# A change to a kernel

A Trainium2 kernel in raw Bass. Each change is traced through the code before it is run; then its result is given, and at the end why.

## The inputs

From the reference program:

~~~python
D_MODEL = 1024
BATCH = 1
SEQ = 512
DEPTH = 1
DEC_BATCH = 8
DEC_SEQ = 1
PAST_LEN = 4096
PAGE_SIZE = 128
CHUNK_A = 128
A_WIDTH = D_MODEL
A_HEADS = 8
A_HEAD_DIM = A_WIDTH // A_HEADS
B_HEADS = 4
B_KEY_DIM = D_MODEL // 2
B_VAL_DIM = D_MODEL
B_HK = B_KEY_DIM // B_HEADS
B_HV = B_VAL_DIM // B_HEADS
GATE_RANK = 16
GATE_NORMALIZER = 16.0
CHUNK_B = 64
N_MEM = 256
C_HEADS = 4
C_WIDTH = D_MODEL
C_HD = C_WIDTH // C_HEADS
N_BRANCH = 3
EPS = 1e-6
IN_SIZES = (A_WIDTH, A_WIDTH, A_WIDTH, B_KEY_DIM, B_KEY_DIM, B_VAL_DIM, GATE_RANK,
            B_VAL_DIM, C_WIDTH, C_WIDTH, N_BRANCH * D_MODEL)
IN_COLS = sum(IN_SIZES)
kernel_name = "gated_parallel_gmlp_gla_memxattn_step"
_drawn_inputs = setup_inputs
def setup_inputs(seed: int = 0) -> dict:
    key = jax.random.key(seed)
    ks = jax.random.split(key, 24)
    f32 = jnp.float32
    nrm = lambda k, shape, sc: jax.random.normal(k, shape, f32) * sc
    return {
        "x_prompt": nrm(ks[0], (BATCH, SEQ, D_MODEL), 1.0),
        "x_sample": nrm(ks[1], (DEC_BATCH, DEC_SEQ, D_MODEL), 1.0),
        "state_gla": nrm(ks[2], (DEPTH, DEC_BATCH, B_HEADS, B_HK, B_HV), 0.5),
        "cache_mem_k": nrm(ks[3], (DEPTH, DEC_BATCH, N_MEM, C_HEADS, C_HD), 1.0),
        "cache_mem_v": nrm(ks[4], (DEPTH, DEC_BATCH, N_MEM, C_HEADS, C_HD), 1.0),
        "mem_prompt": nrm(ks[5], (BATCH, N_MEM, D_MODEL), 1.0),
        "g_norm": 1.0 + nrm(ks[6], (DEPTH, D_MODEL), 0.05),
        "w_in": nrm(ks[7], (DEPTH, D_MODEL, IN_COLS), D_MODEL ** -0.5),
        "b_gate": nrm(ks[8], (DEPTH, N_BRANCH * D_MODEL), 0.1),
        "w_s": nrm(ks[9], (DEPTH, A_HEADS, CHUNK_A, CHUNK_A), CHUNK_A ** -0.5),
        "b_s": 1.0 + nrm(ks[10], (DEPTH, A_HEADS, CHUNK_A), 0.1),
        "ln_v_g": 1.0 + nrm(ks[11], (DEPTH, A_WIDTH), 0.05),
        "ln_v_b": nrm(ks[12], (DEPTH, A_WIDTH), 0.05),
        "w_g_up": nrm(ks[13], (DEPTH, GATE_RANK, B_KEY_DIM), GATE_RANK ** -0.5),
        "b_g": nrm(ks[14], (DEPTH, B_KEY_DIM), 0.1),
        "gn_g": 1.0 + nrm(ks[15], (DEPTH, B_HV), 0.05),
        "g_mem": 1.0 + nrm(ks[16], (DEPTH, D_MODEL), 0.05),
        "w_mem_kv": nrm(ks[17], (DEPTH, D_MODEL, 2 * C_WIDTH), D_MODEL ** -0.5),
        "w_branch": nrm(ks[18], (DEPTH, N_BRANCH, A_WIDTH, D_MODEL), A_WIDTH ** -0.5),
        "w_out": nrm(ks[19], (DEPTH, D_MODEL, D_MODEL), D_MODEL ** -0.5),
        "g_final": 1.0 + nrm(ks[20], (D_MODEL,), 0.05),
    }
def setup_inputs(seed=0):
    import zlib
    import numpy as np
    out = dict(_drawn_inputs(seed))
    spreads = {}
    factors = {'b_gate': 3.911, 'b_s': 2.957, 'gn_g': 4.042, 'cache_mem_k': 3.839, 'cache_mem_v': 3.033}
    for name, (base, spread) in spreads.items():
        noise = np.random.default_rng([zlib.crc32(name.encode()), seed]).standard_normal(out[name].shape)
        drawn = base * np.exp(spread * noise) if base else spread * noise
        out[name] = __import__('jax').numpy.asarray(drawn.astype(out[name].dtype))
    for name, factor in factors.items():
        out[name] = (out[name] * factor).astype(out[name].dtype)
    return out
~~~

## The kernel

This version passes the check below. Parts that the changes do not touch are left out, as marked.

~~~python
from contextlib import ExitStack
import concourse.bass as bass
from concourse import mybir
ALU = mybir.AluOpType
ACT = mybir.ActivationFunctionType
F32 = mybir.dt.float32
F32R = mybir.dt.float32r
AX_X = mybir.AxisListType.X
P = 128
D = 1024
KT = D // P
T = 512
NT = T // P
B = 8
TT = T + B
HALF = TT // 2
# ... lines 17 to 32 left out
O_BZ = O_GD + RANK
O_CQ = O_BZ + D
O_CZ = O_CQ + D
O_GA = O_CZ + D
O_GB = O_GA + D
O_GC = O_GB + D
NAMES = ["QK", "K", "V", "BV", "BZ", "CQ", "GB", "AZ", "PB", "AV", "AU", "GA", "PA", "CZ", "GC", "PC", "OUT"]
# ... lines 40 to 46 stand in the diff
HALVED = ("BV", "AV")
BEHIND = [NAMES[BLK[n] + 1] for n in HALVED]
IRREGULAR = {"QK", "K", "V", "BZ", "CQ", "GB", "AZ", "PB", "AV", "AU", "GA", "PA", "CZ", "GC"}
def first(name):
    return KT * BLK[name]
def wait(eng, sem, value):
    if isinstance(value, int) and value <= 0:
# ... lines 54 to 62 left out
def bass_gated_parallel_step(nc, x_prompt, x_sample, state_gla, cache_mem_k, cache_mem_v,
# ... lines 64 to 68 left out
    scr_qT = nc.dram_tensor("scr_qT", [P, KT, T], F32, kind="Internal").ap()
# ... lines 70 to 80 left out
    with ExitStack() as ctx:
        def sb(name, shape, dt=F32):
            return ctx.enter_context(nc.sbuf_tensor(name, shape, dt))
# ... lines 84 to 94 left out
        def sem(name):
            if name not in sems:
                sems[name] = ctx.enter_context(nc.semaphore(name))
            return sems[name]
        h_hi = sb("h_hi", [P, KT, TT], F32R)
        h_lo = sb("h_lo", [P, KT, TT], F32R)
        x_hi = sb("x_hi", [P, KT, TT], F32R)
        x_lo = sb("x_lo", [P, KT, TT], F32R)
        gate = sb("gate", [P, KT, TT])
# ... lines 104 to 119 left out
        stok = sb("stok", [B, D])
        ident = sb("ident", [P, P])
        tri = sb("tri", [P, 2, P])
        prm = sb("prm", [P, 42])
        gn1, gm1, bg1, gnc = prm[:, 0:KT], prm[:, KT:2 * KT], prm[:, 2 * KT:5 * KT], prm[:, 5 * KT:42]
        small = sb("small", [P, 96])
        qsT = sb("qsT", [P, KT, B])
        hs = sb("hs", [P, KT, B])
# ... lines 128 to 130 left out
        ssq, rstd = small[:, 0:8], small[:, 8:16]
        cols = small[:, 16:24].rearrange("p (h c) -> p h c", c=2)
# ... lines 133 to 140 left out
        eps_col = small[:, 70:71]
# ... lines 142 to 162 left out
        junk, junk_v = tok_flat[:, 0:D], tok_flat[:, D:2 * D]
# ... lines 164 to 172 left out
        mtmp = piece(work, 3 * D, (TT,))
# ... lines 174 to 182 left out
        x0_in = piece(mz_flat, 0, (NT, D))
# ... lines 184 to 192 left out
        q_raw = piece(work, 0, (2, T))
# ... lines 194 to 201 left out
        mm = ctx.enter_context(nc.psum_tensor("mm", [P, 2, 2, 512], F32))
        p45 = ctx.enter_context(nc.psum_tensor("p45", [P, 2, 512], F32))
        p67 = ctx.enter_context(nc.psum_tensor("p67", [P, 2, 512], F32))
        o_bank = [mm[:, n // 2, n % 2, :] for n in range(4)]
        p45_8 = p45[:, :, :].rearrange("p a (b c) -> p (a b) c", c=P)
        p67_8 = p67[:, :, :].rearrange("p a (b c) -> p (a b) c", c=P)
        p45_4 = p45[:, :, :].rearrange("p a (b c) -> p (a b) c", c=256)
        p67_4 = p67[:, :, :].rearrange("p a (b c) -> p (a b) c", c=256)
        prm_rows = stage[0:42, 1, 0:P]
        prm_bank = p67[:, 1, 384:426]
        def x_bank(u):
            return (p45, p67)[u // 2 % 2][:, u % 2, 0:HX]
        w_loaded = [sem("w_loaded0"), sem("w_loaded1")]
        hi_ready = sem("hi_ready")
        split_done = sem("split_done")
        prod_done = sem("prod_done")
        evac_done = sem("evac_done")
        tr_done = sem("tr_done")
        tr_used = sem("tr_used")
        stage_used = sem("stage_used")
        spilled = {n: [sem(f"{n}_spilled0"), sem(f"{n}_spilled1")] for n in ("K", "CQ")}
        ring_states = B // 4
        ring_keys = ring_states + B * MT // 4
        row_v = [B // 2, B // 2, 0]
        block = ctx.enter_context(nc.Block())
# ... lines 227 to 234 stand in the diff
            for name in NAMES:
                def body(it, g):
                    for s in range(2):
                        wait(sp, split_done, g + 2 * s - 2)
                        src = source[name][:, bass.ds(it * 512 + 256 * s, 256)]
                        sp.dma_start(raw[:, s], src.rearrange("(k p) c -> p k c", p=P)).then_inc(w_loaded[s], 16)
                if name == "QK":
                    body(1, 4)
                else:
                    with sp.Fori(0, 2) as it:
                        body(it, it * 4 + first(name))
            for i in range(2):
                n = i + 2
                sp.wait_ge(sem("y_full"), i + 1)
                sp.dma_start(y_prompt[0, n * P:(n + 1) * P, :], tok[:, n, :]).then_inc(sem("y_stored"), 16)
            sp.wait_ge(sem("y_full"), 3)
            sp.dma_start(y_sample.rearrange("b t d -> (b t) d"), stok[:, :]).then_inc(sem("y_stored"), 16)
            sp.wait_ge(sem("y_low"), 1)
            sp.wait_ge(sem("y_full"), 4)
            sp.dma_start(y_prompt[0, 0:P, :], tok[:, 0, :]).then_inc(sem("y_stored"), 16)
            sp.wait_ge(sem("y_low"), 2)
            sp.dma_start(y_prompt[0, P:2 * P, 0:512], tok[:, 1, 0:512]).then_inc(sem("y_stored"), 16)
            sp.wait_ge(sem("y_full"), 5)
            sp.dma_start(y_prompt[0, P:2 * P, 512:D], tok[:, 1, 512:D]).then_inc(sem("y_stored"), 16)
            sp.wait_ge(sem("kv_stored"), 32)
            sp.wait_ge(sem("st_stored"), 16)
            sp.wait_ge(sem("vns_stored"), 16)
            sp.wait_ge(sem("y_stored"), 16 * 6)
        @block.gpsimd
        def _(pool):
            steps = [0]
            def link(*instructions):
                for ins in instructions:
                    ins.then_inc(sem("pool_link"), 1)
                steps[0] += len(instructions)
                pool.wait_ge(sem("pool_link"), steps[0])
            link(pool.memset(ident[:, :], 0.0), pool.memset(tri[:, :, :], TRI))
            pool.affine_select(out=ident[:, :], in_=ident[:, :], compare_op=ALU.not_equal, fill=1.0, base=0,
                               pattern=[[-1, P]], channel_multiplier=1).then_inc(sem("ident_ready"), 1)
            link(*[pool.affine_select(out=tri[:, a, :], in_=tri[:, a, :], compare_op=ALU.is_ge, fill=0.0, base=0,
                                      pattern=[[1, P]], channel_multiplier=-1) for a in range(2)])
            pool.memset(tri[0:SUB, 0, SUB:P], 0.0).then_inc(sem("tri_ready"), 1)
            pool.wait_ge(sem("x_rs"), 3)
            with nc.allow_non_contiguous_dma(reason="a row's first column and sixteen columns of a weight"):
                pool.dma_start(gd_raw[:, :, :], win[:, O_GD:O_GD + P].rearrange("(k p) c -> p k c", p=P)).then_inc(sem("params_loaded"), 16)
                pool.dma_start(w00[:, :], w_s[0, :, 0, 0:1].rearrange("h o -> o h").broadcast_to([P, AH])).then_inc(sem("params_loaded"), 16)
# ... lines 281 to 291 left out
            pool.dma_start(scr_v, stok[:, :]).then_inc(sem("vs_stored"), 16)
            for j in range(KT):
                pool.wait_ge(evac_done, first("CQ") + j + 1)
                pool.dma_start(scr_qT[:, j, :], stage[:, j % 2, 0:T]).then_inc(spilled["CQ"][j % 2], 16)
            def load_state(b):
                pool.dma_start(s_in[:, b % 4], state_gla[0, b].rearrange("h k v -> k h v")).then_inc(sem(f"ring_loaded{b % 4}"), 16)
            def load_sample_v(b):
                pool.dma_start(v_bc[b % 2], scr_v[b:b + 1, :].broadcast_to([P, D])).then_inc(sem(f"row_loaded{b % 2}"), 16)
# ... lines 300 to 328 left out
            def load_q(b):
                pool.dma_start(q_bc[:, b % 3], scr_q[b:b + 1, :].broadcast_to([P, D])).then_inc(sem(f"row_loaded{b % 3}"), 16)
# ... lines 331 to 342 left out
            pool.dma_start(lng, ln_v_g[0:1, :].broadcast_to([P, D])).then_inc(sem("a_loaded"), 16)
            pool.dma_start(lnb, ln_v_b[0:1, :].broadcast_to([P, D])).then_inc(sem("a_loaded"), 16)
            pool.dma_start(bs_bc.rearrange("p h t -> p (h t)"), b_s.rearrange("l h t -> l (h t)").broadcast_to([P, D])).then_inc(sem("a_loaded"), 16)
# ... lines 346 to 352 left out
            pool.dma_start(vn_sample.rearrange("l b t h c -> (l b t) (h c)"), stok[:, :]).then_inc(sem("vns_stored"), 16)
# ... lines 354 to 379 left out
            pool.dma_start(x_in, x_prompt[0].rearrange("(n p) d -> p n d", p=P)).then_inc(sem("end_loaded"), 16)
            pool.dma_start(gf_bc, g_final.rearrange("(a d) -> a d", a=1).broadcast_to([P, D])).then_inc(sem("end_loaded"), 16)
# ... lines 382 to 384 left out
            pool.dma_start(xs_in, x_sample.rearrange("b t d -> (b t) d")).then_inc(sem("end_loaded"), 16)
        @block.scalar
        def _(act):
            A = nc.scalar.activation
            steps = [0]
            def link(*instructions):
                for ins in instructions:
                    ins.then_inc(sem("act_link"), 1)
                steps[0] += len(instructions)
                act.wait_ge(sem("act_link"), steps[0])
            def hi(t, j, pair_loads, paired=False):
# ... lines 396 to 399 left out
                A(w_hi[:, j], raw[:, j // 2, :, (j % 2) * P:(j % 2 + 1) * P], ACT.Copy).then_inc(hi_ready, 1)
            def square(rows, out, col):
                n = rows.shape[0]
                return A(out, rows, ACT.Square, accum_out=ssq[0:n, col:col + 1])
            def mem_squares():
                act.wait_ge(sem("mem_loaded"), 16)
                link(square(mem_in[:, 0, :], junk, 5))
                act.wait_ge(sem("x_sq"), 3)
                A(rstd[:, 5:5 + MT], ssq[:, 5:5 + MT], ACT.Sqrt, scale=1.0 / D, bias=eps_col[:, :]).then_inc(sem("rt_x"), 1)
# ... lines 409 to 455 stand in the diff
                if k == 3:
                    evac_first(2)
            evac_first(3)
            def evac_values(it, j, g):
                if j % 2 == 0:
                    return
                act.wait_ge(prod_done, g + j + 1)
                cs = slice((4 * it + j - 1) * P, (4 * it + j + 1) * P)
                for n in range(MT):
                    A(tok[:, 2 + n, cs], mm[:, j // 2, n, 0:2 * P], ACT.Copy).then_inc(evac_done, 1)
            def evac_halves(name, it, j, g):
                if j % 2 == 0:
                    return
                f = ACT.Gelu_apprx_tanh if name == "AV" else ACT.Copy
                act.wait_ge(prod_done, g + j)
                wait(act, tr_done, it * 4 + j + (TR[name] - 1))
                A(stage[:, 0, 0:TT - 256], mm[:, 0, 0, 0:TT - 256], f)
                A(stage[:, 1, 0:TT - 256], mm[:, 1, 0, 0:TT - 256], f).then_inc(evac_done, 1)
                act.wait_ge(prod_done, g + j + 1)
                cs = bass.ds((it * 4 + j - 1) * P, 2 * P)
                A(tok[:, 0, cs], mm[:, 0, 1, 0:2 * P], f)
                A(tok[:, 1, cs], mm[:, 1, 1, 0:2 * P], f).then_inc(evac_done, 1)
            def evac(name, it, j, g):
# ... lines 479 to 487 left out
                src = mm[:, j % 2, :, 0:HALF]
# ... lines 489 to 503 left out
                if name == "K":
                    ins = A(stage[:, j % 2, 0:MEM], mm[:, j % 2, 0, 0:MEM], ACT.Copy)
                elif name in ("PB", "PA", "PC", "OUT"):
                    ins = A(st, src, ACT.Copy)
                elif name == "CQ":
                    A(qsT[:, c, :], mm[:, j % 2, 1, HALF - B:HALF], ACT.Copy).then_inc(sem("qs_ready"), 1)
                    ins = A(st, src, ACT.Copy)
                elif name == "QK":
                    if c >= X_T:
# ... lines 513 to 524 left out
            def hooks(name, c):
# ... lines 526 to 530 left out
                if name == "K" and c == 0:
                    act.wait_ge(sem("params_loaded"), 32)
                    A(gd_hi[:, :, :], gd_raw[:, :, :], ACT.Copy).then_inc(sem("gd_hi_ready"), 1)
                if name == "V" and c == 0:
                    act.wait_ge(sem("gd_ones"), 1)
                    act.wait_ge(sem("gd_done"), 1)
                    A(gdT[0:RANK, :].rearrange("p (a b) -> p a b", a=2), p67[0:RANK, :, 0:HALF], ACT.Copy).then_inc(sem("gdT_ready"), 1)
# ... lines 538 to 547 left out
                if name == "AZ" and c == 6:
                    act.wait_ge(sem("obs_full"), 2)
                    A(x_hi[:, :, T:TT], mz[:, :, T:TT], ACT.Copy).then_inc(sem("obs_hi"), 1)
# ... lines 551 to 554 left out
                if name == "GA":
                    act.wait_ge(sem("mix_ready"), c + 1)
                    A(x_hi[:, c, :], t1[:, c, :], ACT.Copy).then_inc(sem("mix_hi"), 1)
                u = KT * (BLK[name] - BLK["CZ"]) + c
                if 0 <= u < 16:
# ... lines 560 to 568 left out
                    if u == KT - 1:
                        act.wait_ge(sem("ocz_ready"), 1)
                        A(x_hi[:, :, T:TT], t1[:, :, T:TT], ACT.Copy).then_inc(sem("oc_hi"), 1)
# ... lines 572 to 629 left out
            def ln_root(n):
                rows = P if n < NT else B
# ... lines 632 to 763 left out
        def _(pe):
            MM, TRP = nc.tensor.matmul, nc.tensor.transpose
# ... lines 766 to 836 left out
                        pe.wait_ge(sem("xT_lo"), min(X_M, X_M + k - 3))
# ... lines 838 to 949 left out
            def mix(h):
# ... lines 951 to 958 left out
                TRP(p67[:, h % 2, 0:B], stok[:, h * P:(h + 1) * P], ident[0:B, 0:B]).then_inc(sem("mix_done"), 1)
# ... lines 960 to 1015 left out
            def out_columns(j, k):
                hi, lo = out_weight(j, k, w_hi, w_lo)
                ins = None
                for wp, xp in ((hi, h_lo), (lo, h_hi), (hi, h_hi)):
                    last = ins is not None and xp is h_hi and wp is hi
                    ins = MM(o_bank[j % 4][:, 0:TT - 256], wp, xp[:, k, 256:TT], start=(k == 0 and xp is h_lo),
                             stop=(k == KT - 1 and last))
                return ins
            def out_turn(j):
# ... lines 1025 to 1027 left out
                for n in range(2):
                    TRP(p45[:, j % 2, n * P:(n + 1) * P], stage[:, j % 2, n * P:(n + 1) * P], ident[:, :])
                TRP(p67[0:B, j % 2, 0:P], stage[:, j % 2, 256:TT - 256], ident[:, :]).then_inc(tr_done, 1)
            def out_rows(n, half):
                g, ts = 2 * n + half, slice(n * P, (n + 1) * P)
                pe.wait_ge(evac_done, first("OUT") + 5 + g)
                for k in range(KT):
                    hi, lo = (w_hi[:, :, k, :], w_lo[:, :, k, :]) if half == 0 else (x_hi[:, k, 0:512], x_lo[:, k, 0:512])
                    MM(o_bank[g], h_lo[:, k, ts], hi, start=(k == 0), stop=False)
                    MM(o_bank[g], h_hi[:, k, ts], lo, start=False, stop=False)
                    ins = MM(o_bank[g], h_hi[:, k, ts], hi, start=False, stop=(k == KT - 1))
                ins.then_inc(prod_done, 1)
            def out_project():
# ... lines 1041 to 1061 left out
                        out_turn(j - 2)
                out_rows(0, 0)
                out_turn(6)
                out_turn(7)
                out_rows(0, 1)
                out_rows(1, 0)
# ... lines 1068 to 1074 stand in the diff
                ins.then_inc(sem("xT_done"), 1)
            def first_half(j, a):
                c0, c1, u0 = (0, HX, X_A) if a == 0 else (HX, TT, X_B)
                pe.wait_ge(split_done, j + 1)
                if a == 1:
                    pe.wait_ge(sem("first_evac"), j + 1)
                for k in range(KT):
                    if j == 0:
                        pe.wait_ge(sem("xT_lo"), u0 + k + 1)
# ... lines 1084 to 1108 stand in the diff
            for name in NAMES[:-1]:
                if name == "V":
                    pe.wait_ge(sem("xT_lo"), X_M)
                    pe.wait_ge(sem("gd_split"), 1)
                    for k in range(KT):
                        for wp, xp in ((gd_hi, h_lo), (gd_lo, h_hi), (gd_hi, h_hi)):
                            for a in range(2):
                                ins = MM(p67[:, a, 0:HALF], wp[:, k, :], xp[:, k, a * HALF:(a + 1) * HALF],
                                         start=(k == 0 and xp is h_lo), stop=(k == KT - 1 and wp is gd_hi and xp is h_hi))
# ... lines 1118 to 1124 left out
                def body(it, g):
                    for j in range(4):
# ... lines 1127 to 1130 left out
                        elif name != "QK" or g + j >= X_T:
# ... lines 1132 to 1141 left out
        def _(dve):
            V = nc.vector
            steps = [0]
            def link(ins):
                steps[0] += 1
                ins.then_inc(sem("dve_link"), 1)
                dve.wait_ge(sem("dve_link"), steps[0])
            def f32(x):
                return x.bitcast(F32)
            def lo(t, j):
# ... lines 1152 to 1154 left out
                V.tensor_tensor(w_lo[:, j], raw[:, j // 2, :, (j % 2) * P:(j % 2 + 1) * P], f32(w_hi[:, j]),
                                ALU.subtract).then_inc(split_done, 1)
            def post(name, it, j, g):
                c = it * 4 + j
                cs = bass.ds(c * P, P)
                if name in TR:
# ... lines 1161 to 1164 left out
                    else:
                        V.tensor_copy(stok[:, cs], p67[0:B, j % 2, 0:P]).then_inc(sem("stok_in"), 1)
                        V.tensor_copy(tok[:, 2:4, cs], src[:, 0:2, :]).then_inc(tr_used, 1)
                if name in ST:
# ... lines 1169 to 1171 left out
                    if name == "AU":
                        V.tensor_tensor(t1[:, c, :], t1[:, c, :], s, ALU.mult).then_inc(stage_used, 1)
                    if name == "PB":
                        V.tensor_tensor(mz[:, c, :], gate[:, c, :], s, ALU.mult).then_inc(stage_used, 1)
                    if name in ("PA", "PC"):
                        g2 = gate[:, row, :].rearrange("p o t -> p (o t)")
                        m2 = mz[:, row, :].rearrange("p o t -> p (o t)")
                        V.tensor_tensor(g2, g2, s, ALU.mult).then_inc(stage_used, 1)
                        dve.wait_ge(stage_used, c + (ST[name] + 1))
                        V.tensor_tensor(m2, m2, g2, ALU.add).then_inc(sem("merged"), 1)
                    if name == "PC":
                        dve.wait_ge(sem("m_hi"), c + 1)
                        V.tensor_tensor(h_lo[:, row, :], mz[:, row, :], f32(h_hi[:, row, :]), ALU.subtract).then_inc(sem("m_lo"), 1)
            def hooks(name, c):
                if name == "QK" and c == 1:
# ... lines 1187 to 1193 stand in the diff
                if name == "QK" and 3 <= c <= 6:
                    dve.wait_ge(sem("prm_ready"), 1)
                    for k in (2 * c - 6, 2 * c - 5):
                        dve.wait_ge(sem("memT_hi"), k + 1)
                        V.scalar_tensor_tensor(out=x_lo[:, k, 0:MEM], in0=x_bank(X_M + k), scalar=gm1[:, k:k + 1],
                                               in1=f32(x_hi[:, k, 0:MEM]), op0=ALU.mult, op1=ALU.subtract).then_inc(sem("memT_lo"), 1)
                if name == "K" and c == 0:
                    dve.wait_ge(sem("gd_hi_ready"), 1)
                    V.tensor_tensor(gd_lo[:, :, :], gd_raw[:, :, :], f32(gd_hi[:, :, :]), ALU.subtract).then_inc(sem("gd_split"), 1)
                q = KT * (BLK[name] - BLK["BZ"]) + c
                if 4 <= q <= 20:
                    n, step = divmod(q - 4, 4)
                    if step == 0:
                        if n >= 1:
                            dve.wait_ge(sem("o_rt"), n)
                            V.reciprocal(rden[:, 0:BH], rstd[:, 0:BH]).then_inc(sem("o_rs"), 1)
# ... lines 1210 to 1227 left out
                if name == "AZ" and c == 6:
                    dve.wait_ge(sem("so_rt"), 1)
                    V.reciprocal(rden[:, 0:1], rstd[:, 0:1]).then_inc(sem("so_rs"), 1)
                    dve.wait_ge(sem("onsT_done"), 1)
                    for a in range(2):
                        m = mz[:, a:KT:2, T:TT]
                        o = p45[:, 0, a * P:(a + 1) * P].rearrange("p (h c) -> p h c", c=32)[:, :, 0:B]
                        V.scalar_tensor_tensor(out=m, in0=o, scalar=gnc[:, a:a + 1], in1=m,
                                               op0=ALU.mult, op1=ALU.mult).then_inc(sem("obs_full"), 1)
                    dve.wait_ge(sem("obs_hi"), 1)
                    V.tensor_tensor(x_lo[:, :, T:TT], mz[:, :, T:TT], f32(x_hi[:, :, T:TT]), ALU.subtract).then_inc(sem("obs_ready"), 1)
                if name == "PB" and c == 1:
                    dve.wait_ge(sem("dq_T"), 1)
                    V.tensor_copy(work[0:B, 2048:2048 + D].rearrange("p (a b) -> p a b", a=2), p67[0:B, :, :]).then_inc(sem("dq_ready"), 1)
                if name == "AV" and c >= 1:
                    decode_scores(range(max(0, 2 * c - 3), 2 * c - 1))
                if name == "AU":
                    if c == 6:
                        dve.wait_ge(sem("wsT_done"), 1)
                        dve.wait_ge(sem("st_stored"), 16)
                        V.scalar_tensor_tensor(out=wsT, in0=p45_8, scalar=1.0 / TRI, in1=tri[:, 1:2, :].broadcast_to([P, AH, P]),
                                               op0=ALU.mult, op1=ALU.mult).then_inc(sem("wsT_ready"), 1)
# ... lines 1250 to 1268 left out
                if name == "CZ" and c == 0:
                    att_lo(0)
                    dve.wait_ge(sem("docs_done"), 1)
                    V.tensor_copy(ocs[:, :, :], p67[:, 0, 0:KT * B].rearrange("p (k b) -> p k b", b=B)).then_inc(sem("ocs_ready"), 1)
                u = KT * (BLK[name] - BLK["CZ"]) + c
                if 0 <= u < 16:
# ... lines 1275 to 1279 left out
                    if step == 1:
                        dve.wait_ge(sem("apT_hi"), h + 1)
                        V.tensor_tensor(pT_lo[:, :, :], p67[:, :, :], f32(pT_hi[:, :, :]), ALU.subtract).then_inc(sem("apT_lo"), 1)
                    if step == 2:
# ... lines 1284 to 1286 left out
                        V.tensor_tensor(tc, p45[:, :, :], tc, ALU.mult).then_inc(sem("oc_full"), 1)
                        n_hi = h + 1 if h < 2 else h + 2
                        dve.wait_ge(sem("oc_hi"), n_hi)
                        V.tensor_tensor(x_lo[:, 2 * h:2 * h + 2, 0:T], tc, f32(x_hi[:, 2 * h:2 * h + 2, 0:T]), ALU.subtract).then_inc(sem("oc_lo"), 1)
                    if u == KT - 1:
                        dve.wait_ge(evac_done, first("CZ") + KT)
                        V.tensor_tensor(t1[:, :, T:TT], t1[:, :, T:TT], ocs[:, :, :], ALU.mult).then_inc(sem("ocz_ready"), 1)
                        dve.wait_ge(sem("oc_hi"), 3)
                        V.tensor_tensor(x_lo[:, :, T:TT], t1[:, :, T:TT], f32(x_hi[:, :, T:TT]), ALU.subtract).then_inc(sem("oc_lo"), 1)
            def gla_gates(n):
                dve.wait_ge(sem("zln"), n + 1)
                V.scalar_tensor_tensor(out=gl, in0=p67[:, 0, :], scalar=0.0, in1=gl, op0=ALU.min,
                                       op1=ALU.subtract).then_inc(sem("gl_ready"), 1)
            def gla_ops(n):
# ... lines 1301 to 1310 left out
                V.tensor_tensor(e5, k[:, :, 0:SUB], e5, ALU.mult).then_inc(sem("ops_ready"), 1)
                dve.wait_ge(sem("exps"), 5 * n + 5)
                V.scalar_tensor_tensor(out=eB, in0=q, scalar=Q_SCALE, in1=eB, op0=ALU.mult, op1=ALU.mult).then_inc(sem("ops_ready"), 1)
# ... lines 1314 to 1341 left out
            def sample_prepare():
# ... lines 1343 to 1348 left out
                V.scalar_tensor_tensor(out=egs, in0=p67[:, 0, 0:BH * B].rearrange("p (h b) -> p h b", b=B), scalar=0.0,
                                       in1=zs, op0=ALU.min, op1=ALU.subtract).then_inc(sem("szg"), 1)
            def sample_state(b):
# ... lines 1352 to 1358 left out
                for h in range(BH):
                    V.tensor_scalar(tmp_kv[:, h, :], v_bc[b % 2][:, h * BV:(h + 1) * BV], ksT[:, h, b:b + 1], None, ALU.mult).then_inc(sem("tmp_kv"), 1)
                dve.wait_ge(sem(f"ring_loaded{s}"), 16 * (b // 4 + 1))
                for h in range(BH):
                    dve.wait_ge(sem("tmp_kv"), BH * b + h + 1)
                    V.scalar_tensor_tensor(out=s_in[:, s, h, :], in0=s_in[:, s, h, :], scalar=egs[:, h, b:b + 1],
                                           in1=tmp_kv[:, h, :], op0=ALU.mult, op1=ALU.add).then_inc(sem("ss_ready"), 1)
            def layer_norm(n):
                rows, r = (tok[:, n, :], P) if n < NT else (stok[:, :], B)
# ... lines 1368 to 1375 left out
                V.tensor_scalar(rows, rows, mv[0:r, 0:1], lrst[0:r, :], ALU.subtract, ALU.mult).then_inc(sem("ln_norm"), 1)
                if n == NT:
# ... lines 1378 to 1380 left out
                    V.tensor_tensor(rows, rows, lnb[0:B, :], ALU.add).then_inc(sem("vns_ready"), 1)
            def mix(h):
# ... lines 1383 to 1389 left out
                V.tensor_tensor(t1[:, h, :], t1[:, h, :], mtmp, ALU.mult).then_inc(sem("mix_ready"), 1)
                dve.wait_ge(sem("mix_hi"), h + 1)
                V.tensor_tensor(x_lo[:, h, :], t1[:, h, :], f32(x_hi[:, h, :]), ALU.subtract).then_inc(sem("mix_lo"), 1)
# ... lines 1393 to 1402 left out
            def decode_softmax():
# ... lines 1404 to 1406 left out
                V.tensor_scalar(dstat[0:n, 1:2], dstat[0:n, 0:1], -C_SCALE, None, ALU.mult).then_inc(sem("dmx"), 1)
                dve.wait_ge(sem("dexp"), 1)
                link(V.reciprocal(dstat[0:n, 3:4], dstat[0:n, 2:3]))
                V.tensor_scalar(p32, p32, dstat[0:n, 3:4], None, ALU.mult).then_inc(sem("dp_ready"), 1)
            def att_lo(h):
                for n, (dst, src, top) in enumerate(((x_lo[:, 2 * h:2 * h + 2, 0:T], q_raw, x_hi[:, 2 * h:2 * h + 2, 0:T]),
                                                     (k_lo[:, :, :], k_raw, k_hi[:, :, :]), (v_lo[:, :, :], v_raw, v_hi[:, :, :]))):
                    dve.wait_ge(sem("ap_hi"), 3 * h + n + 1)
                    V.tensor_tensor(dst, src, f32(top), ALU.subtract).then_inc(sem("ap_lo"), 1)
            def att_soft(h):
                dve.wait_ge(sem("asc_done"), h + 1)
                link(V.tensor_reduce(mx, p45_4, AX_X, ALU.max))
                V.tensor_scalar(nmx, mx, -C_SCALE, None, ALU.mult).then_inc(sem("anmx"), 1)
                dve.wait_ge(sem("aexp"), NT * (h + 1))
                link(V.reciprocal(rden, den))
                for n in range(NT):
                    V.tensor_scalar(prob[:, n, :], prob[:, n, :], rden[:, n:n + 1], None, ALU.mult).then_inc(sem("ap_ready"), 1)
            def out_lo(j):
                dve.wait_ge(hi_ready, first("OUT") + j + 1)
                src = raw[:, j % 4 // 2, :, (j % 2) * P:(j % 2 + 1) * P]
                cs = slice((j - 4) * P, (j - 3) * P)
                dst, top = (w_lo[:, j], w_hi[:, j]) if j < 4 else (x_lo[:, :, cs], x_hi[:, :, cs])
                V.tensor_tensor(dst, src, f32(top), ALU.subtract).then_inc(split_done, 1)
            def out_place(j):
                dve.wait_ge(tr_done, KT * len(TR) + j + 1)
                cs = slice(j * P, (j + 1) * P)
                V.tensor_tensor(tok[:, 2:4, cs], p45[:, j % 2, 0:256].rearrange("p (n c) -> p n c", c=P), x_in[:, 2:4, cs],
                                ALU.add).then_inc(tr_used, 1)
                V.tensor_tensor(stok[:, cs], p67[0:B, j % 2, 0:P], xs_in[:, cs], ALU.add).then_inc(tr_used, 1)
            def out_add(n, half):
                g, cs = 2 * n + half, slice(512 * half, 512 * half + 512)
                dve.wait_ge(prod_done, first("OUT") + KT + g + 1)
                V.tensor_tensor(tok[:, n, cs], o_bank[g], x_in[:, n, cs], ALU.add).then_inc(sem("o_added"), 1)
            def out_scale(n, squared):
                dve.wait_ge(sem("o_sq"), squared)
                V.tensor_scalar(obias[:, n, :], osq[:, n, 0:1], 1.0 / D, EPS, ALU.mult, ALU.add).then_inc(sem("o_scaled"), 1)
                V.tensor_tensor(tok[:, n, 0:512], tok[:, n, 0:512], gf_bc[:, 0:512], ALU.mult).then_inc(sem("o_scaled"), 1)
            def out_root(rows, col, scaled):
                r = rows.shape[0]
                dve.wait_ge(sem("y_rt"), scaled)
                V.reciprocal(o_inv[0:r, col:col + 1], rstd[0:r, col:col + 1]).then_inc(sem("y_rs"), 1)
                dve.wait_ge(sem("y_rs"), scaled)
            def out_finish(rows, col, scaled):
                r = rows.shape[0]
                out_root(rows, col, scaled)
                V.scalar_tensor_tensor(out=rows, in0=rows, scalar=o_inv[0:r, col:col + 1], in1=gf_bc[0:r, :],
                                       op0=ALU.mult, op1=ALU.mult).then_inc(sem("y_full"), 1)
            def out_last(n, scaled):
                out_root(tok[:, n, :], n, scaled)
                V.scalar_tensor_tensor(out=tok[:, n, 512:D], in0=tok[:, n, 512:D], scalar=o_inv[:, n:n + 1], in1=gf_bc[:, 512:D],
                                       op0=ALU.mult, op1=ALU.mult).then_inc(sem("y_full"), 1)
            def out_stage():
# ... lines 1459 to 1466 left out
                out_finish(stok[:, :], NT, 3)
                out_add(0, 1)
                out_last(0, 4)
                out_add(1, 0)
                out_scale(1, 6)
                out_add(1, 1)
# ... lines 1473 to 1523 stand in the diff
                if name == "BV":
                    dve.wait_ge(sem("kv_stored"), 32)
                    dve.wait_ge(sem("kv_stored"), 32)
                if name == "AV":
                    for s in range(4):
                        dve.wait_ge(sem(f"ss_stored{s}"), 16 * B // 4)
                def body(it, g):
                    for j in range(4):
                        if name != "QK" or g + j + 2 >= X_T:
# ... lines 1533 to 1542 left out
_INS = ['x_prompt', 'x_sample', 'state_gla', 'cache_mem_k', 'cache_mem_v', 'mem_prompt', 'g_norm', 'w_in',
# ... lines 1544 to 1565 left out
~~~

## The check

Each version is built for the chip and then run in the instruction-level simulator with its race detector on. The run must end, and the outputs must be finite and agree with the reference within bounds. A version can fail by a data race, a semaphore race, a deadlock, NaN or inf, wrong values, a read of memory that it has not written, or a refusal by the build. The simulator fills memory that was never written with NaN and refuses most reads of bytes that still belong to an earlier tile. The race detector takes semaphore waits and drains, with what follows from them, as order. Queue order serves between TensorE's matmuls and transposes, except in the row-tile case below; on another engine it does not order a compute instruction's write after an earlier compute instruction's read, whatever the distance. It also counts as data races, when nothing orders them, two engines on one PSUM bank and 32-partition quadrant, reads included; two matmuls from different row tiles of one tiling mode into one bank and quadrant; and two Pool instructions in which different Q7 cores both read or both write the same 16 partitions, the cores being counted from each operand's start partition. A wait on an engine's compute instruction covers its earlier compute instructions. Most reads of SBUF or PSUM bytes last written under another tensor's name are refused, padding included.

## Change 1, to the kernel above

~~~diff
--- before.py
+++ after.py
@@ -40,7 +40,7 @@
 BLK = {n: i for i, n in enumerate(NAMES)}
 NTILES = KT * len(NAMES)
 HX = 2 * P
-X_S, X_A, X_B, X_M = 0, 1, 1 + KT, 1 + 2 * KT
+X_A, X_S, X_B, X_M = 0, KT, 1 + KT, 1 + 2 * KT
 X_T = 4
 TR = {n: KT * i for i, n in enumerate(["K", "BV", "AV"])}
 ST = {n: KT * i for i, n in enumerate(["PB", "AU", "PA", "PC"])}
@@ -227,8 +227,12 @@
         @block.sync
         def _(sp):
             for a in range(2):
-                x_src = x_prompt[0, a * HX:(a + 1) * HX, :].rearrange("(n p) d -> p n d", p=P)
-                sp.dma_start(x0_in[:, 2 * a:2 * a + 2, :], x_src).then_inc(sem(f"x_loaded{a}"), 16)
+                if a == 0:
+                    for n in range(2):
+                        sp.dma_start(x0_in[:, n, :], x_prompt[0, n * P:(n + 1) * P, :]).then_inc(sem(f"x_loaded{n}"), 16)
+                else:
+                    x_src = x_prompt[0, HX:T, :].rearrange("(n p) d -> p n d", p=P)
+                    sp.dma_start(x0_in[:, 2:4, :], x_src).then_inc(sem("x_loaded2"), 16)
                 w_src = source["QK"][:, a * 256:(a + 1) * 256]
                 sp.dma_start(raw[:, a], w_src.rearrange("(k p) c -> p k c", p=P)).then_inc(w_loaded[a], 16)
             sp.dma_start(mem_in, mem_prompt[0].rearrange("(n p) d -> p n d", p=P)).then_inc(sem("mem_loaded"), 16)
@@ -409,47 +413,46 @@
             def mem_hi_part(k):
                 act.wait_ge(sem("memT_done"), k + 1)
                 A(x_hi[:, k, 0:MEM], x_bank(X_M + k), ACT.Copy, scale=gm1[:, k:k + 1]).then_inc(sem("memT_hi"), 1)
-            def x_roots(a):
-                act.wait_ge(sem("x_sq"), a + 1)
-                A(rstd[:, 2 * a:2 * a + 2], ssq[:, 2 * a:2 * a + 2], ACT.Sqrt, scale=1.0 / D,
-                  bias=eps_col[:, :]).then_inc(sem("rt_x"), 1)
             def x_hi_part(u):
-                k, c0 = (u - X_A, 0) if u < X_B else (u - X_B, HX)
+                k, c0 = (u - X_A, 0) if u < X_S else (u - X_B, HX)
                 act.wait_ge(sem("xT_done"), u + 1)
                 A(h_hi[:, k, c0:c0 + HX], x_bank(u), ACT.Copy, scale=gn1[:, k:k + 1]).then_inc(sem("xT_hi"), 1)
             def evac_first(j):
                 act.wait_ge(sem("first_done"), j + 1)
                 A(t1[:, j, 0:HX], mm[:, j % 2, j // 2, 0:HX], ACT.Copy).then_inc(sem("first_evac"), 1)
-            act.dma_start(stok[:, :], x_sample.rearrange("b t d -> (b t) d")).then_inc(sem("start_loaded"), 16)
             for at, src in ((0, g_norm), (KT, g_mem), (2 * KT, b_gate), (5 * KT, gn_g)):
                 rows = src[0].rearrange("(k p) -> k p", p=P)
                 act.dma_start(prm_rows[at:at + rows.shape[0], :], rows).then_inc(sem("start_loaded"), 16)
+            act.dma_start(stok[:, :], x_sample.rearrange("b t d -> (b t) d")).then_inc(sem("start_loaded"), 16)
             act.wait_ge(sem("eps_ready"), 1)
             link(A(lstd, eps_col, ACT.Sqrt))
-            act.wait_ge(sem("start_loaded"), 80)
-            link(square(stok[:, :], junk[0:B, :], NT))
-            A(rstd[0:B, NT:NT + 1], ssq[0:B, NT:NT + 1], ACT.Sqrt, scale=1.0 / D, bias=eps_col[0:B, :]).then_inc(sem("rt_x"), 1)
+            act.wait_ge(sem("x_loaded0"), 16)
+            link(square(x0_in[:, 0, :], junk, 0))
+            A(rstd[:, 0:1], ssq[:, 0:1], ACT.Sqrt, scale=1.0 / D, bias=eps_col[:, :]).then_inc(sem("rt_x"), 1)
+            act.wait_ge(sem("x_rs"), 1)
+            A(x0_in[:, 0, :], x0_in[:, 0, :], ACT.Copy, scale=rstd[:, 0:1]).then_inc(sem("x_n_act"), 1)
+            act.wait_ge(sem("x_sq"), 1)
+            A(rstd[:, 1:2], ssq[:, 1:2], ACT.Sqrt, scale=1.0 / D, bias=eps_col[:, :]).then_inc(sem("rt_x"), 1)
             act.wait_ge(sem("prm_T"), 1)
             A(prm[:, :], prm_bank, ACT.Copy).then_inc(sem("prm_ready"), 1)
-            act.wait_ge(sem("x_loaded0"), 16)
-            link(square(x0_in[:, 0, :], junk, 0))
-            x_roots(0)
-            act.wait_ge(sem("xsT_full"), 1)
-            A(h_hi[:, :, T:TT], hs[:, :, :], ACT.Copy).then_inc(sem("xT_hi"), 1)
-            act.wait_ge(sem("x_rs"), 2)
-            A(x0_in[:, 1, 512:D], x0_in[:, 1, 512:D], ACT.Copy, scale=rstd[:, 1:2]).then_inc(sem("x_n_act"), 1)
             act.wait_ge(sem("prm_ready"), 1)
             for k in range(KT):
                 x_hi_part(X_A + k)
                 if k == 1:
                     hi(0, 0, 16)
             hi(1, 1, 16)
-            act.wait_ge(sem("x_loaded1"), 16)
+            act.wait_ge(sem("x_loaded2"), 16)
             link(square(x0_in[:, 2, :], junk, 2))
             hi(2, 2, 16)
-            x_roots(1)
+            act.wait_ge(sem("x_sq"), 2)
+            A(rstd[:, 2:4], ssq[:, 2:4], ACT.Sqrt, scale=1.0 / D, bias=eps_col[:, :]).then_inc(sem("rt_x"), 1)
+            act.wait_ge(sem("start_loaded"), 80)
+            link(square(stok[:, :], junk[0:B, :], NT))
+            A(rstd[0:B, NT:NT + 1], ssq[0:B, NT:NT + 1], ACT.Sqrt, scale=1.0 / D, bias=eps_col[0:B, :]).then_inc(sem("rt_x"), 1)
             hi(3, 3, 16)
             evac_first(0)
+            act.wait_ge(sem("xsT_full"), 1)
+            A(h_hi[:, :, T:TT], hs[:, :, :], ACT.Copy).then_inc(sem("xT_hi"), 1)
             evac_first(1)
             for k in range(KT):
                 x_hi_part(X_B + k)
@@ -1068,7 +1071,7 @@
                 out_rows(1, 1)
             pe.wait_ge(sem("ident_ready"), 1)
             def x_turn(u):
-                a, k = (0, u - X_A) if u < X_B else (1, u - X_B)
+                a, k = (0, u - X_A) if u < X_S else (1, u - X_B)
                 wait(pe, sem("xT_lo"), u - 3)
                 for n in range(2):
                     ins = TRP(x_bank(u)[:, n * P:(n + 1) * P], x0_in[:, 2 * a + n, k * P:(k + 1) * P], ident[:, :])
@@ -1084,25 +1087,28 @@
                     for wp, xp in ((w_hi, h_lo), (w_lo, h_hi), (w_hi, h_hi)):
                         ins = MM(mm[:, j % 2, j // 2, 0:c1 - c0], wp[:, j, k, :], xp[:, k, c0:c1],
                                  start=(k == 0 and xp is h_lo), stop=(k == KT - 1 and wp is w_hi and xp is h_hi))
+                    if a == 0 and j == 0 and k < 2:
+                        x_turn(X_A + 6 + k)
                     if a == 0 and j == X_T - 1:
                         if k == 0:
-                            pe.wait_ge(sem("x_n"), 5)
+                            pe.wait_ge(sem("x_n"), 4)
                         x_turn(X_B + k)
                 ins.then_inc(prod_done if a == 1 else sem("first_done"), 1)
-            pe.wait_ge(sem("ident_ready"), 1)
             pe.wait_ge(sem("start_loaded"), 80)
             TRP(prm_bank, prm_rows, ident[0:42, 0:42]).then_inc(sem("prm_T"), 1)
-            pe.wait_ge(sem("xs_n"), 1)
-            for k in range(KT):
-                ins = TRP(x_bank(X_S)[:, k * B:(k + 1) * B], stok[:, k * P:(k + 1) * P], ident[0:B, 0:B])
-            ins.then_inc(sem("xT_done"), 1)
-            pe.wait_ge(sem("x_n"), 2)
-            for k in range(KT):
+            pe.wait_ge(sem("x_n_act"), 1)
+            pe.wait_ge(sem("x_n"), 1)
+            for k in range(6):
                 if k == 4:
-                    pe.wait_ge(sem("x_n_act"), 1)
-                    pe.wait_ge(sem("x_n"), 3)
+                    pe.wait_ge(sem("x_n"), 2)
                 x_turn(X_A + k)
             for j in range(X_T):
+                if j == X_T - 1:
+                    pe.wait_ge(sem("xs_n"), 1)
+                    pe.wait_ge(sem("xT_lo"), X_S - 3)
+                    for k in range(KT):
+                        ins = TRP(x_bank(X_S)[:, k * B:(k + 1) * B], stok[:, k * P:(k + 1) * P], ident[0:B, 0:B])
+                    ins.then_inc(sem("xT_done"), 1)
                 first_half(j, 0)
             for j in range(X_T):
                 first_half(j, 1)
@@ -1187,7 +1193,7 @@
                     dve.wait_ge(sem("mem_loaded"), 16)
                     V.tensor_tensor_reduce(junk_v, mem_in[:, 1, :], mem_in[:, 1, :], 1.0, 0.0, ALU.mult, ALU.add,
                                            ssq[:, 6:7]).then_inc(sem("x_sq"), 1)
-                    dve.wait_ge(sem("rt_x"), 4)
+                    dve.wait_ge(sem("rt_x"), 5)
                     link(V.reciprocal(rstd[:, 5:5 + MT], rstd[:, 5:5 + MT]))
                     for n in range(MT):
                         V.tensor_scalar(mem_in[:, n, :], mem_in[:, n, :], rstd[:, 5 + n:6 + n], None, ALU.mult).then_inc(sem("mem_n"), 1)
@@ -1473,51 +1479,50 @@
                 out_last(1, 5)
             V.memset(eps_col, EPS).then_inc(sem("eps_ready"), 1)
             V.memset(gdT, 1.0).then_inc(sem("gd_ones"), 1)
-            def x_square(a):
-                dve.wait_ge(sem(f"x_loaded{a}"), 16)
-                n = 2 * a + 1
-                if a == 1:
-                    dve.wait_ge(sem("x_sq"), 1)
+            def x_square(n):
                 V.tensor_tensor_reduce(junk_v, x0_in[:, n, :], x0_in[:, n, :], 1.0, 0.0, ALU.mult, ALU.add,
                                        ssq[:, n:n + 1]).then_inc(sem("x_sq"), 1)
-            def x_root(a):
-                dve.wait_ge(sem("rt_x"), a + 2)
-                V.reciprocal(rstd[:, 2 * a:2 * a + 2], rstd[:, 2 * a:2 * a + 2]).then_inc(sem("x_rs"), 1)
-                dve.wait_ge(sem("x_rs"), a + 2)
+            def x_root(rows, cols, roots):
+                dve.wait_ge(sem("rt_x"), roots)
+                V.reciprocal(rstd[0:rows, cols], rstd[0:rows, cols]).then_inc(sem("x_rs"), 1)
             def x_scale(n, c0, c1):
                 V.tensor_scalar(x0_in[:, n, c0:c1], x0_in[:, n, c0:c1], rstd[:, n:n + 1], None, ALU.mult).then_inc(sem("x_n"), 1)
             def x_lo_part(u):
-                k, c0 = (u - X_A, 0) if u < X_B else (u - X_B, HX)
+                k, c0 = (u - X_A, 0) if u < X_S else (u - X_B, HX)
                 dve.wait_ge(sem("xT_hi"), u + 1)
                 V.scalar_tensor_tensor(out=h_lo[:, k, c0:c0 + HX], in0=x_bank(u), scalar=gn1[:, k:k + 1],
                                        in1=f32(h_hi[:, k, c0:c0 + HX]), op0=ALU.mult, op1=ALU.subtract).then_inc(sem("xT_lo"), 1)
-            dve.wait_ge(sem("rt_x"), 1)
-            V.reciprocal(rstd[0:B, NT:NT + 1], rstd[0:B, NT:NT + 1]).then_inc(sem("x_rs"), 1)
-            dve.wait_ge(sem("x_rs"), 1)
-            V.tensor_scalar(stok[:, :], stok[:, :], rstd[0:B, NT:NT + 1], None, ALU.mult).then_inc(sem("xs_n"), 1)
-            x_square(0)
+            x_root(P, slice(0, 1), 1)
+            dve.wait_ge(sem("x_loaded1"), 16)
+            x_square(1)
+            x_root(P, slice(1, 2), 2)
+            dve.wait_ge(sem("x_rs"), 2)
+            x_scale(1, 0, 512)
+            x_scale(1, 512, D)
             dve.wait_ge(sem("prm_ready"), 1)
-            dve.wait_ge(sem("xT_done"), X_S + 1)
-            V.tensor_tensor(hs[:, :, :], x_bank(X_S)[:, 0:KT * B].rearrange("p (k b) -> p k b", b=B),
-                            gn1[:, :].unsqueeze(2).broadcast_to([P, KT, B]), ALU.mult).then_inc(sem("xsT_full"), 1)
-            x_root(0)
-            x_scale(0, 0, 512)
-            x_scale(1, 0, 512)
-            x_scale(0, 512, D)
-            dve.wait_ge(sem("xsT_full"), 1)
-            dve.wait_ge(sem("xT_hi"), X_S + 1)
-            V.tensor_tensor(h_lo[:, :, T:TT], hs[:, :, :], f32(h_hi[:, :, T:TT]), ALU.subtract).then_inc(sem("xT_lo"), 1)
             for k in range(KT):
                 x_lo_part(X_A + k)
                 if k == 1:
                     lo(0, 0)
             lo(1, 1)
-            x_square(1)
+            dve.wait_ge(sem("x_loaded2"), 16)
+            dve.wait_ge(sem("x_sq"), 1)
+            x_square(3)
             lo(2, 2)
-            x_root(1)
+            x_root(P, slice(2, 4), 3)
+            dve.wait_ge(sem("x_rs"), 3)
             x_scale(2, 0, D)
             x_scale(3, 0, D)
             lo(3, 3)
+            x_root(B, slice(NT, NT + 1), 4)
+            dve.wait_ge(sem("x_rs"), 4)
+            V.tensor_scalar(stok[:, :], stok[:, :], rstd[0:B, NT:NT + 1], None, ALU.mult).then_inc(sem("xs_n"), 1)
+            dve.wait_ge(sem("xT_done"), X_S + 1)
+            V.tensor_tensor(hs[:, :, :], x_bank(X_S)[:, 0:KT * B].rearrange("p (k b) -> p k b", b=B),
+                            gn1[:, :].unsqueeze(2).broadcast_to([P, KT, B]), ALU.mult).then_inc(sem("xsT_full"), 1)
+            dve.wait_ge(sem("xsT_full"), 1)
+            dve.wait_ge(sem("xT_hi"), X_S + 1)
+            V.tensor_tensor(h_lo[:, :, T:TT], hs[:, :, :], f32(h_hi[:, :, T:TT]), ALU.subtract).then_inc(sem("xT_lo"), 1)
             for k in range(KT):
                 x_lo_part(X_B + k)
             for name in NAMES[:-1]:
~~~

### Trace

1. Hunks in the diff's order.
   - Constants: `X_A, X_S, X_B, X_M = 0, KT, 1 + KT, 1 + 2 * KT`, so 0, 8, 9, 17. The sample tile moves from unit 0 to unit 8.
   - Sync: the first half of x arrives as two DMAs, on `x_loaded0` and `x_loaded1`; the second half is on `x_loaded2`.
   - Scalar: `x_roots` goes. Row block 0 is squared, rooted and scaled on this engine, the root of block 1 follows, and only then comes the `prm_bank` copy. The sample square and root move after `hi(2, 2, 16)`.
   - Tensor: the guard before the first x turns is now `x_n_act` 1 and `x_n` 1. Turns 6 and 7 go inside `first_half(0, 0)`. Sample transposes go before `first_half(3, 0)`, and `x_n` 5 becomes 4.
   - Vector hook: `rt_x` 4 becomes 5.
   - Vector start: the order becomes root 0, square 1, root 1, scale 1, then `prm_ready`; the sample work follows `lo(3, 3)`.

2. Bank map. `x_bank(u)` is `(p45, p67)[u // 2 % 2][:, u % 2, 0:HX]`. Unit 0 is p45 bank 0, unit 1 is p45 bank 1, unit 2 is p67 bank 0, unit 3 is p67 bank 1. Unit 8 is p45 bank 0 and unit 9 is p45 bank 1. `prm_bank = p67[:, 1, 384:426]` lies in p67 bank 1, the bank of unit 3, over all 128 partitions. The columns are disjoint, 0:256 against 384:426, but the Trainium skill's PSUM page makes a collision a matter of bank and quadrant, whichever columns are touched.

3. Root counts. `rt_x` rises by block 0 (1), block 1 (2), blocks 2 and 3 (3), sample (4), memory (5). Vector waits for 1, 2, 3, 4, and the hook for 5: these match. `x_rs` gives 1, 2, 3, 4; Scalar waits for 1 before using `rstd[:, 0:1]`, and Vector waits for 2, 3 and 4 before the other scales. `x_sq` rises by block 1 (1), block 3 (2), memory (3), and Scalar's waits of 1, 2 and 3 match.

4. In-place scaling of x. Block 0: the square is linked before the root, and `act.wait_ge(sem("x_rs"), 1)` precedes the scaling Copy. Block 1: Vector's square increments `x_sq`, Scalar waits for it before its Sqrt, and Vector waits for `rt_x` 2 and `x_rs` 2 before `x_scale(1, ...)`. Read before write is ordered. Block 2: its square is linked before `rt_x` 3, and block 3 follows through `x_sq` 2.

5. Turn data. Turn 0 reads `x0_in[:, 0, 0:128]` and `x0_in[:, 1, 0:128]`. `x_n_act` 1 covers all of block 0, and `x_n` 1 covers columns 0:512 of block 1, enough for k = 0 to 3. At k = 4, `x_n` 2 covers 512:1024. For the second half, `x_n` 4 covers blocks 2 and 3. The data side holds.

6. Does the prm copy finish before unit 3 is written? Tensor issues `TRP(prm_bank, ...)` with `prm_T`, then waits for `x_n_act` 1 and `x_n` 1, then runs turns 0, 1, 2, 3. In each, `wait(pe, sem("xT_lo"), u - 3)` gives -3, -2, -1 and 0; the helper tests `value <= 0`, so none of them waits on anything. Turn 3 thus has only the two guards.

7. What those guards imply. `x_n_act` comes from the scaling Copy, which Scalar issues before `act.wait_ge(sem("prm_T"), 1)`. `x_n` 1 comes from `x_scale(1, 0, 512)`, behind `x_rs` 2, behind `rt_x` 2, which is the Sqrt issued just before the `A(prm[:, :], prm_bank, ACT.Copy)`. Vector's `dve.wait_ge(sem("prm_ready"), 1)` stands after both block-1 scales. So every chain into Tensor ends at a Scalar instruction earlier than the prm copy.
   In the old order Vector waited for `prm_ready` before its x scales, so `x_n` 2 carried that copy into Tensor's order; that link is gone.

8. Is there an order the other way? The prm copy waits for `prm_T` only, which precedes turn 3 on Tensor. Nothing makes the copy wait for turn 3 or turn 3 for the copy. Scalar's read of p67 bank 1 and Tensor's write to p67 bank 1, in all four quadrants, are unordered. This holds in any timing, since the relation is built from semaphores. Turns 0 to 2 use other banks. Turn 4 waits for `xT_lo` 1, which implies `prm_ready`, but it comes after turn 3.

9. Deadlock search. Turn 4 needs `xT_lo` 1 and turn 5 needs 2; Vector supplies them from turns 0 and 1. `first_half(0, 0)` waits for `split_done` 1, given by `lo(0, 0)` after k = 1, and for `xT_lo` 1. After k = 0 it runs turn 6 (`xT_lo` 3) and after k = 1 turn 7 (`xT_lo` 4); at k = 6 it needs `xT_lo` 7, available since turn 6 was issued long before. No cycle.

10. Sample part. Before `first_half(3, 0)`, Tensor waits for `xs_n` 1 and `xT_lo` 5. Vector reaches the sample scale after `rt_x` 4, which Scalar gives before `hi(3, 3, 16)`, and Vector's preceding `lo(3, 3)` depends on that same `hi`. Scalar's next item needs `first_done` 1, already due. Vector then waits for `xT_done` 9, Scalar for `xsT_full`, and `xT_hi` reaches 9, then `xT_lo` 9. Turn 9 waits for `xT_lo` 6, turn 12 for 9, turn 16 for 13. Scalar's `evac_first(1)` needs only `first_done` 2. The chain progresses.
    Unit 8 reuses p45 bank 0 after unit 4; `xT_lo` 5 covers unit 4's reads. Unit 9 reuses p45 bank 1 after unit 5, covered by 6.

11. Pool still waits for `x_rs` 3, which now precedes the sample root. Whether `gd_raw` or `w00` shares bytes with something then live lies in left-out lines, so nothing is concluded.

12. Weighing. Counts, x data and liveness trace clean. The fault is Scalar's read of `prm_bank` against Tensor's transposes of unit 3 in p67 bank 1, with no semaphore path between them. A detector that counts a shared bank and quadrant should report it, early in the run, and before any value comparison. The forecast is a data race.

Verdict before the run: it fails with a data race (chance of passing: 4 in 100).

### Result

The version failed with a data race.

~~~text
PsumBankConflict: PSUM bank conflict (core 0): Activation READ(p67) and the earlier PE WRITE(p67) both use PSUM bank 7, partitions 0-31, and nothing orders them: the earlier instruction is PE instruction #9 and engine Activation is only synchronized with PE instructions through #1.
Prior Instruction I-2033 :  PE Matmult out=[dt.float32@p67_set+640:[[1024, 128], [1, 128]]] in=[dt.float32@ident_set:[[128, 128], [1, 128]], dt.float32@mz_set+1408:[[4160, 128], [1, 128]]] start_tensor_calc=True stop_tensor_calc=True is_transpose=True tile_size=(128, 128) tile_position=(0, 0)  update:S[xT_done]++1
Current Instruction I-756 : ACT Activation wait:S[prm_T]>=1 out=[dt.float32@prm_set:[[42, 128], [1, 42]]] in=[dt.float32@p67_set+896:[[1024, 128], [1, 42]], 0, 1, 0] func=ActivationFunctionType.Copy  update:S[prm_ready]++1
~~~

## Trying a fix

Steps 6 to 8 found it: bank 7 is p67 bank 1; PE #1 is `TRP(prm_bank, ...)`, #9 is turn 3's second transpose at `p67_set+640`, and I-756 reads +896. Turn 3 needs `prm_ready`; waiting there leaves turns 0 to 2 early and Vector's new order intact.

~~~diff
--- before.py
+++ after.py
@@ -1100,4 +1100,6 @@
             pe.wait_ge(sem("x_n"), 1)
             for k in range(6):
+                if k == 3:
+                    pe.wait_ge(sem("prm_ready"), 1)
                 if k == 4:
                     pe.wait_ge(sem("x_n"), 2)
~~~

`prm_ready` is raised by the copy out of `prm_bank`, so every write of unit 3 follows that read. The copy needs `prm_T`, `x_rs` 1 and `x_sq` 1, all supplied without turn 3, so no cycle arises and no count moves. Units 7 and 11 are already guarded by `xT_lo`. What remains is a second fault in the moved sample part or in bytes shared through left-out lines; the printed counts and bank reuse trace clean. Chance of passing: 88 in 100.

The patched version passed the check.

The pass confirms that ordering turn 3 behind `prm_ready` closes the conflict, with no second fault in the moved sample part; the patched version was not run on a chip. The wait cures the fault and adds no order beyond it: turns 0 to 2 stay free, and only turn 3 gives up its overlap with the parameter copy, since turn 4 already waits for `xT_lo` 1, which follows that copy. A wait for `prm_ready` before Vector's `x_scale(1, 0, 512)` would also serve, but would hold turns 0 to 2 back too.

## Why change 1 failed

The deciding rule, one bank and 32-partition quadrant for two engines, stands in the message and in the Trainium skill's PSUM page. That page measured Tensor writes against Scalar reads: the chip raises `PSUM_COLLISION` and readers mostly get wrong data. A chip is harmed whenever the two overlap (not run). Before the change, Vector waited for `prm_ready` ahead of its x scales, so Tensor's `x_n` 2 put the copy before unit 3.

The trace in hindsight. The forecast was right. Steps 2, 6 and 7 decided it, and they hold. The patched version supports the closures of steps 3, 9 and 10 on root counts, turns and sample ordering, since it keeps those lines and adds only one wait on Tensor. Step 11 rested on left-out lines and concluded nothing; the pass leaves no simulator complaint there.

To carry over. When loads or scales are reordered ahead of a small PSUM copy that shares a bank with later transposes, check for each access by another engine to that bank and quadrant that some order, such as a semaphore chain, still puts it wholly before or wholly after the copy, even at disjoint columns.
